# A change to a kernel

A Trainium2 kernel in Tile. Each change is traced through the code before it is run; then its result is given, and at the end why.

## The inputs

From the reference program:

~~~python
D_MODEL = 1024
BATCH = 1
SEQ = 1024
DEPTH = 1
D_MIX = D_MODEL
D_MLSTM = D_MIX // 2
N_MLSTM_HEADS = 4
MLSTM_HEAD_DIM = D_MLSTM // N_MLSTM_HEADS
D_NA = D_MIX - D_MLSTM
N_NA_HEADS = 8
NA_HEAD_DIM = D_NA // N_NA_HEADS
GRID_W = 64
WIN_H_MAX = 8
WIN_W = 16
CHUNK = 128
CONV_W = 3
N_GATE = 4 * N_MLSTM_HEADS
D_FF = 4 * D_MODEL
D_PLE = 256
RMS_EPS = 1e-6
SPLITS = (D_MLSTM, D_MLSTM, D_MLSTM, D_MLSTM, N_GATE, D_NA, D_NA, D_NA)
D_IN_PROJ = sum(SPLITS)
kernel_name = "hybrid_mlstm_natten_block"
_first_inputs = setup_inputs
_narrow_inputs = setup_inputs
~~~

The reference program's inputs, by name, type and shape:

~~~text
x: float32 [1, 1024, 1024]
p: float32 [1, 1, 1024, 256]
norm1_g: float32 [1, 1024]
w_in: float32 [1, 1024, 3600]
conv_w: float32 [1, 3, 1024]
conv_b: float32 [1, 1024]
gate_b: float32 [1, 16]
mlstm_norm_g: float32 [1, 4, 128]
q_norm_g: float32 [1, 8, 64]
k_norm_g: float32 [1, 8, 64]
rpb: float32 [1, 8, 15, 31]
w_out: float32 [1, 1024, 1024]
norm2_g: float32 [1, 1024]
w_ff1: float32 [1, 1024, 4096]
w_ff2: float32 [1, 4096, 1024]
ple_norm_g: float32 [1, 1024]
w_ple_gate: float32 [1, 1024, 1024]
w_ple_up: float32 [1, 256, 1024]
~~~

## The kernel

This version passes the check below. Parts that the changes do not touch are left out, as marked.

~~~python
from contextlib import ExitStack, contextmanager
import numpy as np
import concourse.bacc as _bacc
import concourse.bass as bass
import concourse.tile as tile
from concourse import mybir
from concourse._compat import with_exitstack
from concourse.bass_utils import run_bass_kernel_spmd
F32 = mybir.dt.float32
F32R = mybir.dt.float32r
AF = mybir.ActivationFunctionType
ALU = mybir.AluOpType
PSUM = bass.MemoryType.PSUM
DRAM = bass.MemoryType.DRAM
P = 128
T = 1024
D = 1024
KT = 8
# ... lines 19 to 40 left out
FF = 4096
# ... lines 42 to 50 left out
def tile_block(ctx, tc, xT, pT, w_in, w_out, w_ff1, w_ff2, w_gate, w_up, vecs, gate_b, rpbp, con,
# ... lines 52 to 54 left out
    V, S, G, TE = nc.vector, nc.scalar, nc.gpsimd, nc.tensor
# ... lines 56 to 58 left out
    cp = ctx.enter_context(tc.tile_pool(name="cp", bufs=1))
    big = ctx.enter_context(tc.tile_pool(name="big", bufs=1))
    wp_ctx = tc.tile_pool(name="wp", bufs=2)
    wp = wp_ctx.__enter__()
    dr = ctx.enter_context(tc.tile_pool(name="dr", bufs=1, space=DRAM))
    pmm = ctx.enter_context(tc.tile_pool(name="pmm", bufs=3, space=PSUM))
    def utile(name):
        return big.tile([P, T], F32R, tag="u", bufs=16, name=name)
    def utile32(name):
        return big.tile([P, T], F32, tag="u", bufs=16, name=name)
    def htile(name, dt=F32):
        return big.tile([P, T], dt, tag="h", bufs=8, name=name)
# ... lines 71 to 86 left out
    Rb = cp.tile([P, T], F32, name="Rb")
# ... lines 88 to 93 left out
    zd = [dr.tile([P, FF // 256, T], F32, name=f"zd{i}") for i in range(3)]
    zd.append(dr.tile([P, FF // 256, 512], F32, name="zd3"))
# ... lines 96 to 100 left out
    def after(*names):
        with ExitStack() as st:
            for n in names:
                st.enter_context(tc.issue_after(mark[n]))
            yield
    def split(pool, raw, n, tag, name, bufs=None, act_hi=True, lo_eng=None, hl=None):
        hi, lo = hl or [pool.tile([P, n], F32R, tag=tag + x_, name=name + x_, bufs=bufs) for x_ in "hl"]
        if act_hi:
            mark["hi"] = S.activation(hi, raw, AF.Copy).ins
        else:
            V.tensor_copy(hi, raw)
        mark["lo"] = (lo_eng or V).tensor_tensor(lo, raw, hi.bitcast(F32), op=ALU.subtract).ins
        return hi, lo
    def load_w(src, kt, n, name, pool=None, tag="w", act_hi=True, inplace=False):
# ... lines 115 to 119 left out
        hl = (pool.tile([P, kt * n], F32R, tag=tag + "h", name=name + "h"), lo) if inplace else None
        hi, lo = split(pool, raw, kt * n, tag, name, act_hi=act_hi, hl=hl)
        v = lambda t: t.rearrange("p (k n) -> p k n", n=n)
        return v(hi), v(lo)
    def wview(w, k0, k1, c0, c1):
        return w[k0 * P : k1 * P, c0:c1].rearrange("(k p) n -> p k n", p=P)
    def passes(ahi, alo, bhi, blo):
        return ((ahi, bhi), (ahi, blo), (alo, bhi))
    def sumsq_to_rstd(acc, cols, name):
        n = len(cols)
        ps = mmps(name + "ps")
        for i in range(n):
            TE.matmul(ps[:, i : i + 1], acc[:, i * P : (i + 1) * P], ones[:, 0:1], start=True, stop=True)
        ms = cp.tile([P, KT], F32, tag="ms", name=name + "ms", bufs=2)
        mark["ms"] = V.tensor_scalar(ms[:, :n], ps[:, :n], 1.0 / D, EPS, op0=ALU.mult, op1=ALU.add).ins
        rs = cp.tile([P, KT], F32, tag="rs", name=name + "rs", bufs=2)
        mark["rs"] = G.tensor_tensor(rs[:, :n], ms[:, :n], mhalf[:, :n], op=ALU.pow).ins
        return rs
    def bcast_rstd(rs, cols, name, ps_=None):
        for i0 in range(0, len(cols), 4):
            pr = (ps_ or mmps)(f"{name}R{i0}")
            for i in range(i0, i0 + 4):
                TE.transpose(pr[:, (i - i0) * P : (i - i0 + 1) * P], rs[:, i : i + 1].broadcast_to([P, P]), ident)
            S.activation(Rb[:, cols[i0] * P : (cols[i0] + 4) * P], pr, AF.Copy)
    def sw_blocks(j, h1, h2, g1, g2, ta, tb, alloc, B, own, E_=None):
        def block(nm, src, g, E_=V):
# ... lines 146 to 153 left out
        b11, b12, b21, b22 = h1[:, 0:512], h1[:, 512:], h2[:, 0:512], h2[:, 512:]
        d1, t3, t2, t4 = ta[:, 0:512], ta[:, 512:], tb[:, 0:512], tb[:, 512:]
# ... lines 156 to 158 left out
        S.activation(t3, b12, AF.Copy, scale=g1)
        V.scalar_tensor_tensor(t3, b22, g2, t3, op0=ALU.mult, op1=ALU.subtract)
        V.scalar_tensor_tensor(t2, b11, g1, t3, op0=ALU.mult, op1=ALU.add)
# ... lines 162 to 164 left out
        G.tensor_tensor(d1, b12, b11, op=ALU.subtract)
        block("t3", t3, None)
        block("t1", d1, g1)
        V.scalar_tensor_tensor(t4, b21, g2, t2, op0=ALU.mult, op1=ALU.subtract)
        block("t4", t4, None, E_ or V)
    def sw_prep(nm, srcs, s1, E_, mid=None):
        raw = []
        for f in range(2):
            r = wp.tile([P, T], F32, tag="wr", name=f"{nm}_{f}r", bufs=3)
# ... lines 174 to 195 left out
    def sw_prods(nm, w, B, z, part, ps_, mid=None):
        pss = {}
        def prod(an, bn, js=range(4)):
            ps = pss.get(an)
            if ps is None:
                ps = pss[an] = ps_(f"{nm}_{an}_{bn}")
            elif js[-1] == 3:
                js = (3,)
            for j in js:
                for i, (x_, y_) in enumerate(passes(w[an][0][:, j], w[an][1][:, j], *B[bn, j])):
                    TE.matmul(ps, x_, y_, start=j == 0 and i == 0, stop=j == 3 and i == 2)
            return ps
        def add(o, a, b):
            mark["add"] = V.tensor_tensor(o, a, b, op=ALU.add).ins
        c11, c12, c21, u2 = z[0][:, 0:512], z[0][:, 512:], z[1][:, 0:512], z[1][:, 512:]
        if part == 2:
            for an, bn in (("11", "11"), ("12", "21"), ("s2", "t2"), ("s4", "22")):
                prod(an, bn, range(3))
        if part != 1:
            S.activation(u2, prod("11", "11"), AF.Copy)
            add(c11, u2, prod("12", "21"))
            add(u2, u2, prod("s2", "t2"))
        if part:
            add(c12, u2, prod("s4", "22"))
            add(u2, u2, prod("s3", "t3"))
            if mid:
                mid()
            add(c21, u2, prod("22", "t4"))
            p5 = prod("s1", "t1")
            add(c12, c12, p5)
            add(u2, u2, p5)
    nps = [0]
    def ps_mix(pool, tag):
        def ps_(name):
            nps[0] += 1
            return mmps(name) if nps[0] % 8 in (5, 6, 7) else pool.tile([P, 512], F32, tag=tag, name=name)
# ... lines 232 to 241 left out
    def tok_proj(c0, nm, evac, steps=None, inplace=False):
# ... lines 243 to 246 left out
    def tok_steps(ws, nm, evac):
        for j in range(KT):
# ... lines 249 to 255 left out
            t_ = pj.tile([P, 256], F32, tag="B", name=f"{nm}t{j}", bufs=3)
            evac(t_, ps[:, :256], j)
            yield
    def tok_halves(ws, nm, evac):
        pss = [(mmps(f"{nm}p{j}") if j > 4 else m0p.tile([P, 512], F32, tag="m0", name=f"{nm}p{j}"))[:, :256] for j in range(KT)]
# ... lines 261 to 268 left out
                    evac(pj.tile([P, 256], F32, tag="B", name=f"{nm}t{j}", bufs=3), ps, j)
# ... lines 270 to 283 left out
    with tc.tile_pool(name="m0", bufs=2) as m0:
# ... lines 285 to 292 left out
                raw = wp.tile([P, 2, 256], F32, tag="wr", name=f"g0r{k}", bufs=3)
# ... lines 294 to 298 left out
                    raw = wp.tile([P, KT, 16], F32, tag="wr", name="g0rg", bufs=3)
# ... lines 300 to 303 left out
            xr = wp.tile([P, T], F32, tag="wh", name=f"xr{k}")
# ... lines 305 to 320 left out
            prw = wp.tile([P, T], F32, tag="wr", name=f"praw{k}", bufs=3)
# ... lines 322 to 334 left out
        for e in range(8):
            up = htile(f"up{e}")
            es = slice(e * P, (e + 1) * P)
            for hf in range(2):
                hs = slice(hf * 512, (hf + 1) * 512)
# ... lines 340 to 345 left out
            ups.append(up)
# ... lines 347 to 351 left out
        def g0_mm(ps, k, j):
            js = slice(j * P, (j + 1) * P)
            for i, (a, b) in enumerate(passes(uhi[k][:, js], ulo[k][:, js], g0w[0][:, k], g0w[1][:, k])):
                TE.matmul(ps[:, :272], a, b, start=k == 0 and i == 0, stop=k == KT - 1 and i == 2)
        def v_evac(q):
            def evac(t_, ps, j):
                mark["ev"] = S.activation(t_, ps, AF.Copy, scale=rs1[:, j : j + 1]).ins
                nc.sync.dma_start(vd[j * P : (j + 1) * P, q * 256 : (q + 1) * 256], t_)
            return evac
        pss = [m0p.tile([P, 512], F32, tag="m0", name=f"tmp0_{j}") for j in range(5)]
        pss += [mmps(f"tmp0_{j}") for j in (5, 6)]
        for k in range(KT):
            for j in range(7):
                g0_mm(pss[j], k, j)
        rs1 = sumsq_to_rstd(acc, range(KT), "n1")
        pss.append(mmps("tmp0_7"))
        for k in range(KT):
            g0_mm(pss[7], k, 7)
        v1 = tok_proj(1280, "v1", v_evac(1), tok_halves)
        for j in range(8):
            v_evac(0)(pj.tile([P, 256], F32, tag="B", name=f"v0t{j}", bufs=3), pss[j][:, :256], j)
            V.scalar_tensor_tensor(gates[:, j, :], pss[j][:, 256:272], rs1[:, j : j + 1], gbb, op0=ALU.mult, op1=ALU.add)
        dump("rs1", rs1)
        dump("gates", gates)
    def run(it, n=None):
        for i, _ in enumerate(it):
# ... lines 378 to 380 left out
    with tc.tile_pool(name="pq", bufs=1) as pq:
        def t_alloc(nm, j):
            t_ = pq.tile([P, 2, 512], F32R, tag="b", bufs=16, name=f"u{nm}_{j}")
            return t_[:, 0], t_[:, 1]
        def t_blocks(j):
            xs = []
            for s in range(2):
                k = j + 4 * s
                xs.append(htile(f"x{k}"))
                nc.sync.dma_start(xs[s], xT[k * P : (k + 1) * P, :])
                for h_ in range(2):
                    hs = slice(h_ * 512, (h_ + 1) * 512)
                    B1[f"{s + 1}{h_ + 1}", j] = uhi[k][:, hs], ulo[k][:, hs]
            sw_blocks(j, xs[0], xs[1], vcol(V_G1, j), vcol(V_G1, j + 4), htile(f"ta{j}"), htile(f"tb{j}"), t_alloc, B1, False)
        def qk_prep(c):
            pr, na_ = int(ORD[c][1]), ORD[c][0] == "n"
            cols = [(2064 if na_ else 0) + 512 * i + pr * P for i in range(2)]
            s1 = pq.tile([P, 512], F32, tag="s1", name=f"s1q_{c}")
            return sw_prep(f"wq{c}", [wview(w_in, 0, 8, c0, c0 + P) for c0 in cols], s1, V if c == 0 else tuple(V if q in QKE[c] else G for q in range(4)))
        def finish_m(h, z, E_):
            for isk in range(2):
                t, r = 2 * h + isk, z[isk]
                E_.tensor_tensor(r, r, Rb, op=ALU.mult)
# ... lines 404 to 406 left out
                V.scalar_tensor_tensor(y[:, 1:T], r[:, 0 : T - 1], vcol(V_CW, ct * 3), y[:, 1:T], op0=ALU.mult, op1=ALU.add)
                V.scalar_tensor_tensor(y[:, 0 : T - 1], r[:, 1:T], vcol(V_CW, ct * 3 + 2), y[:, 0 : T - 1], op0=ALU.mult, op1=ALU.add)
                S.activation(r, y, AF.Sigmoid)
                if isk:
                    S.activation(y, y, AF.Copy, scale=P ** -0.5)
                G.tensor_tensor(y, y, r, op=ALU.mult)
# ... lines 413 to 416 left out
        def finish_n(pr, z, E_):
            for isk in range(2):
                t, r = 2 * pr + isk, z[isk]
                E_.tensor_tensor(r, r, Rb, op=ALU.mult)
# ... lines 421 to 424 left out
        def na_ssq(t):
            sq = na[t]
            pss = mmps(f"ns{t}")
            for c in range(8):
                TE.matmul(pss[:, c:16:8], sq[:, c * P : (c + 1) * P], blk[:, 0:P:64], start=True, stop=True)
            ms = cp.tile([P, 16], F32, tag="nms", name=f"nms{t}", bufs=8)
            V.tensor_scalar(ms, pss[:, 0:16], 1.0 / 64, EPS, op0=ALU.mult, op1=ALU.add)
            G.tensor_tensor(ms, ms, mhalf[:, 0:16], op=ALU.pow)
            na[t] = ms
        def tables():
            for cb in range(2):
                kw = KW[cb]
                tu = pq.tile([P, 960], F32, tag="tu", name=f"tu{cb}", bufs=1)[:, : 30 * kw].rearrange("p (a s b) -> p a s b", s=2, b=kw)
                G.memset(tu[:, 0, 0, 0:1], 0.0)
                co = C_CM + cb * KW[0]
                for i, b in enumerate((cb, 3 - cb)):
# ... lines 441 to 447 left out
                V.tensor_tensor(tf, tf, cn[:, None, co : co + kw].broadcast_to([P, 30, kw]), op=ALU.add)
# ... lines 449 to 454 left out
        def gate_math():
# ... lines 456 to 465 left out
            V.tensor_scalar(wv_, ab, 1.0, None, op0=ALU.add)
            V.reciprocal(rc_.rearrange("p d h c -> p (d h c)"), wv_.rearrange("p d h c -> p (d h c)"))
            e2 = sc_[0:P, 256:320].rearrange("p (d h c) -> p d h c", d=2, h=4)
            V.scalar_tensor_tensor(e2, wv_, -1.0, ab, op0=ALU.add, op1=ALU.subtract)
# ... lines 470 to 473 left out
            fl = lambda t_: t_.rearrange("p d h c -> p (d h c)")
# ... lines 475 to 477 left out
            TE.matmul(gps[:, 0:32], cn[:, C_TF : C_TF + P], lff[:, 0:32], start=True, stop=True)
            TE.matmul(gps[:, 32:64], cn[:, C_TB : C_TB + P], lff[:, 32:64], start=True, stop=True)
            TE.matmul(gps[:, 64:128], ones, lff, start=True, stop=True)
# ... lines 481 to 491 left out
            TE.transpose(gps2[:64, 0:P], aa, ident)
# ... lines 493 to 502 left out
            TE.matmul(gps3[:, 0:64], ones[0:64, :], dg, start=True, stop=True)
            TE.transpose(gps3[:, 64:128], cmx, ident[0:64, 0:64])
            maxa = sc_[0:P, 768:832]
            V.tensor_copy(maxa, gps3[:, 0:64])
            MP = gk["MP"]
            V.memset(MP, 0.0)
            for d_ in range(2):
                for h in range(4):
                    o = d_ * 32 + h * 8
                    if d_ == 0:
                        dst, s0, s1 = MP[:, o + 1 : o + 8], maxa[:, o : o + 7], bl[:, o : o + 7]
                    else:
                        dst = MP[:, o : o + 7][:, ::-1]
                        s0 = maxa[:, o + 1 : o + 8][:, ::-1]
                        s1 = bl[:, o + 1 : o + 8][:, ::-1]
                    V.tensor_tensor_scan(dst, s0, s1, 0.0, ALU.max, ALU.add)
# ... lines 519 to 530 left out
            V.tensor_tensor(enm, bcum, Mt, op=ALU.add)
# ... lines 532 to 536 left out
            TE.transpose(gps4[:, 0:P], MW, ident)
            MT_ = pj.tile([P, 256], F32, tag="B", name="MT_", bufs=3)[:, :P]
# ... lines 539 to 545 left out
        for j in range(4):
            with after("ld", "ms", "rs", "ev"):
                t_blocks(j)
        w = qk_prep(0)
        bcast_rstd(rs1, range(KT), "n1")
# ... lines 551 to 553 left out
        def finish_qk(c):
            (finish_m if ORD[c][0] == "m" else finish_n)(int(ORD[c][1]), zs.pop(c), G if c < 7 else V)
        tb = tables()
        def table_step(c):
            if c:
                with after("add", "ld"):
                    next(tb, None)
        for c in range(8):
            z = zs[c] = htile(f"zq{c}"), htile(f"zk{c}")
            sw_prods(f"q{c}", w, B1, z, 0, psq)
# ... lines 564 to 572 left out
            sw_prods(f"q{c}", w, B1, z, 1, psq)
# ... lines 574 to 592 left out
    def tab_load(n):
# ... lines 594 to 596 left out
        pool, tag, bufs = tabp[0] if n % TABS else (tb0, "tab0", 1)
# ... lines 598 to 607 left out
        G.memset(tab[bo : bo + 64, dead * 2 * kw : (dead + 4) * 2 * kw], NEG)
        tabs[n] = tab.rearrange("p (a s b) -> p s a b", s=2, b=kw)
    with tc.tile_pool(name="m1", bufs=2) as m1:
        heads = {}
        def mlstm_front(h):
# ... lines 613 to 618 left out
            G.memset(y[:, 0:1], 0.0)
            cs = lambda c: slice(c * P, (c + 1) * P)
            vh = m1.tile([P, 8, 130], F32, tag="vh", name=f"vh{h}")
            nc.sync.dma_start(vh[:, :, 0:P], vd[:, cs(h)].rearrange("(c p) e -> p c e", p=P))
            G.memset(vh[:, :, P:130], 1.0)
            Es, qw = [], []
            for d_ in range(2):
# ... lines 626 to 634 left out
                (G if h else V).tensor_tensor(mb, mb, msk[:, None, :].broadcast_to([P, 8, P]), op=ALU.add)
# ... lines 636 to 638 left out
                Es.append(mb)
                qw.append(w)
            heads[h] = y, vh, Es, qw, q, k
        def mlstm_front2(h):
            y, vh, Es, qw, q, k = heads[h]
            cs = lambda c: slice(c * P, (c + 1) * P)
            kt = m1.tile([P, 8, P], F32, tag="kt", name=f"kt{h}")
            for g in range(2):
                pt = m1p.tile([P, 4, P], F32, tag="t", name=f"pt{h}_{g}")
                for c in range(4):
                    TE.transpose(pt[:, c], k[:, cs(4 * g + c)], ident)
                S.activation(kt[:, 4 * g : 4 * g + 4], pt, AF.Copy)
                pS = m1p.tile([P, 4, P], F32, tag="s", name=f"pS{h}_{g}")
                for c in range(4):
                    TE.matmul(pS[:, c], k[:, cs(4 * g + c)], q[:, cs(4 * g + c)], start=True, stop=True)
# ... lines 654 to 657 left out
        def mlstm_sweeps(h):
            y, vh, Es, qw, kt = heads.pop(h)
# ... lines 660 to 663 left out
            for i in range(8):
# ... lines 665 to 669 left out
                for d_ in range(2):
# ... lines 671 to 673 left out
                    col = slice(o + c, o + c + 1)
                    nk = m1p.tile([P, 2, 129], F32, tag="num", name=f"num{h}_{d_}_{c}", bufs=3)
                    num, kv = nk[:, 0], nk[:, 1]
                    if i:
                        TE.matmul(num, qw[d_][:, c], C, start=True, stop=False)
                    pe_last = TE.matmul(num, Es[d_][:, c], vh[:, c, 0:129], start=i == 0, stop=True)
                    if i < 7:
                        wv = m1.tile([P, 129], F32, tag="wv", name=f"wv{h}_{d_}_{c}", bufs=3)
                        G.tensor_scalar(wv, vh[:, c, 0:129], wj[:, col], 1.0, op0=ALU.mult, op1=ALU.mult)
                        TE.matmul(kv, kt[:, c], wv, start=True, stop=True)
                        Cn = m1.tile([P, 129], F32, tag="C", name=f"C{h}_{d_}_{c}", bufs=4)
                        if i:
                            V.scalar_tensor_tensor(Cn, C, wpv[:, col], kv, op0=ALU.mult, op1=ALU.add)
# ... lines 687 to 693 left out
                    if c not in seen:
                        seen.add(c)
                        S.activation(hh[:, c], num[:, 0:P], AF.Copy, scale=den[:, 1:2])
                    else:
                        V.scalar_tensor_tensor(hh[:, c], num[:, 0:P], den[:, 1:2], hh[:, c], op0=ALU.mult, op1=ALU.add)
                        sq = m1.tile([P, P], F32, tag="hsq", name=f"hsq{h}_{c}", bufs=2)
                        S.activation(sq, hh[:, c], AF.Square, accum_out=ms[:, c : c + 1])
            V.tensor_scalar(ms, ms, 1.0 / P, EPS, op0=ALU.mult, op1=ALU.add)
            rs = m1.tile([P, 8], F32, tag="hrs", name=f"hrs{h}")
            G.tensor_tensor(rs, ms, mhalf[:, 0:8], op=ALU.pow)
            heads[-1 - h] = y, rs, hh
        def mlstm_finish(h):
            y, rs, hh = heads.pop(-1 - h)
# ... lines 707 to 709 left out
            for g in range(2):
                pt = m1p.tile([P, 4, P], F32, tag="t", name=f"py{h}_{g}")
                for c in range(4 * g, 4 * g + 4):
                    V.scalar_tensor_tensor(hh[:, c], hh[:, c], rs[:, c : c + 1], ogs[:, c], op0=ALU.mult, op1=ALU.mult)
                    TE.transpose(pt[:, c - 4 * g], hh[:, c], ident)
                S.activation(y[:, g * 512 : (g + 1) * 512], pt.rearrange("p c l -> p (c l)"), AF.Copy, scale=vcol(V_NG, h))
            y_m.append(y)
            dump(f"y{h}", y)
        nat = {}
        def unit_order(t_, rb):
            v = t_.rearrange("p (b r c i) -> p b c r i", b=2, r=8, c=4)[:, rb]
            return v[:, :, ::-1, ::-1]
        uo = lambda t_: t_.rearrange("p c (r i) -> p c r i", i=16)
        def rstd_rows(t, half):
            ps = mmps(f"nb{t}_{half}")
            for i in range(4):
                c = 4 * half + i
                for s in range(2):
                    col = na[t][:, 8 * s + c : 8 * s + c + 1].broadcast_to([P, 64])
                    TE.matmul(ps[64 * s : 64 * s + 64, i * P : (i + 1) * P], col, ident, start=True, stop=True)
            return ps
        def normed(t, raw, half):
            hs = slice(half * 512, (half + 1) * 512)
            gcol = vcol(V_KG, t // 2) if t % 2 else qgs[:, t // 2 : t // 2 + 1]
            V.scalar_tensor_tensor(raw[:, hs], raw[:, hs], gcol, rstd_rows(t, half), op0=ALU.mult, op1=ALU.mult)
        def k_part(pr, raw, kh, kl, half):
            hs = slice(half * 512, (half + 1) * 512)
            normed(2 * pr + 1, raw, half)
            S.activation(kh[:, hs], raw[:, hs], AF.Copy)
            yield
            V.tensor_tensor(kl[:, hs], raw[:, hs], kh[:, hs].bitcast(F32), op=ALU.subtract)
        def q_part(pr, raw, qh, ql, rb):
            normed(2 * pr, raw, rb)
            S.activation(uo(qh), unit_order(raw, rb), AF.Copy)
# ... lines 744 to 749 left out
        def q_views(t_):
            return [t_[:, i * 512 : (i + 1) * 512].rearrange("p (c l) -> p c l", l=P) for i in range(2)]
        def natten_first():
            kr, qr = raw_load(1, wp, "wr", 3), raw_load(0, wp, "wr", 3)
# ... lines 754 to 788 left out
        with after("tk"):
# ... lines 790 to 794 left out
    with tc.tile_pool(name="m2", bufs=2) as m2, tc.tile_pool(name="m2p", bufs=2, space=PSUM) as m2p:
# ... lines 796 to 801 left out
        g3 = lambda t_: t_.rearrange("p (r c) -> p r c", c=64)
        heads2 = (slice(0, 64), slice(64, 128))
        tabp.append((m2, "tab", TABS - 1))
        scs, sms, pts, pvs, vws, ys = {}, {}, {}, {}, {}, {}
        def scores(n):
# ... lines 807 to 809 left out
            ks = (slice(None), slice(rb * 4, rb * 4 + 12), slice(KC0[cb], KC0[cb] + kw))
            scs[n] = [m2p.tile([P, 12, kw], F32, tag="sc", name=f"sc{n}_{s}") for s in range(2)]
            for i, (a, b) in enumerate(passes(qh, ql, kh, kl)):
                for s, hp in enumerate(heads2):
                    TE.matmul(scs[n][s], a[hp, cb], g3(b[hp])[ks], start=i == 0, stop=i == 2)
        def exps(n):
            tab = tabs.pop(n)
            for s, sc in enumerate(scs.pop(n)):
# ... lines 818 to 820 left out
                V.tensor_tensor_reduce(pb, sc.rearrange("p a b -> p (a b)"), tab[:, s], -1.0, -NEG, ALU.add, ALU.min, st[:, 0:1])
# ... lines 822 to 826 left out
        def norm(n, s):
            pb, st = sms[n, s]
            if s:
                G.tensor_scalar(pb, pb, st[:, 2:3], 1.0, op0=ALU.mult, op1=ALU.mult)
            else:
                S.activation(pb, pb, AF.Copy, scale=st[:, 2:3])
        def transposes(n):
            kw = geom(n)[3]
            pts[n] = []
            for s in range(2):
                pb = sms.pop((n, s))[0]
                pt = m2p.tile([P, 3, P], F32, tag="pt", name=f"pt{n}_{s}")
                for j in range(3):
                    TE.transpose(pt[: 4 * kw, j], pb[:, j * 4 * kw : (j + 1) * 4 * kw], ident)
                pts[n].append(pt)
        def pt_copy(n, s):
            kw = geom(n)[3]
            pT = m2.tile([P, 3, P], F32, tag="pT", name=f"pT{n}_{s}", bufs=4)
            if s:
                S.activation(pT[: 4 * kw], pts[n][s][: 4 * kw], AF.Copy)
# ... lines 847 to 849 left out
        def values(n):
# ... lines 851 to 853 left out
            pv, pT = pvs[pr, rb], pts.pop(n)
            for j in range(3):
                for s in range(2):
                    e0 = s * 64
                    TE.matmul(pv[e0 : e0 + 64, cb], vws[pr][: 4 * kw, cb, rb + j, e0 : e0 + 64], pT[s][: 4 * kw, j],
                              start=j == 0, stop=j == 2)
        def values_out(n, lo):
# ... lines 861 to 864 left out
            if not lo:
                if rb == 0:
                    ys[pr] = utile(f"yh{4 + pr}"), utile(f"yl{4 + pr}")
                S.activation(unit_order(ys[pr][0], rb), pv4, AF.Copy)
            else:
                ya, yb = ys[pr]
                V.tensor_tensor(unit_order(yb, rb), pv4, unit_order(ya, rb).bitcast(F32), op=ALU.subtract)
                if rb:
                    yhi.append(ya)
                    ylo.append(yb)
                    dump(f"yb{pr}", ya.bitcast(F32))
        def out_part(e, half, ks, wh, wl, ps_):
            hs = slice(half * 512, (half + 1) * 512)
            ps = ps_(f"op{ks[0]}_{e}_{half}")
            for n, k in enumerate(ks):
                for i, (a, b) in enumerate(passes(wh[:, n], wl[:, n], yhi[k][:, hs], ylo[k][:, hs])):
                    TE.matmul(ps, a, b, start=n == 0 and i == 0, stop=n == len(ks) - 1 and i == 2)
                    yield
            V.tensor_tensor(hres[e][:, hs], hres[e][:, hs], ps, op=ALU.add)
        def w_raw(es, ks):
            raw = wp.tile([P, T], F32, tag="wr", name=f"wo{ks[0]}_{es[0]}r", bufs=3)[:, : len(ks) * len(es) * P]
            nc.sync.dma_start(raw.rearrange("p (k n) -> p k n", k=len(ks)), wview(w_out, ks[0], ks[-1] + 1, es[0] * P, (es[-1] + 1) * P))
            return raw
        def w_split(raw, es, ks):
            h_, l_ = split(wp, raw, raw.shape[1], "w", f"wo{ks[0]}_{es[0]}")
            return [t_.rearrange("p (k n) -> p k n", k=len(ks)) for t_ in (h_, l_)]
# ... lines 891 to 893 left out
        def out_proj(es, ks, ps_, w):
            for n, e in enumerate(es):
                for half in range(2):
                    yield from out_part(e, half, ks, w[0][:, :, n * P : (n + 1) * P], w[1][:, :, n * P : (n + 1) * P], ps_)
        def y_split(h):
            a, b = utile(f"yh{h}"), utile(f"yl{h}")
            S.activation(a, y_m[h], AF.Copy)
            V.tensor_tensor(b, y_m[h], a.bitcast(F32), op=ALU.subtract)
            yhi.append(a)
            ylo.append(b)
        JOBS = [((e, e + 1), ks) for ks in (range(0, 4), range(4, 7)) for e in (0, 2, 4)]
        raws, ws_, done, cur = {}, {}, [0], [0]
        def fill_jobs():
            for i, (es, ks) in enumerate(JOBS):
# ... lines 908 to 910 left out
                for _ in out_proj(es, ks, mmps, ws_.pop(i)):
# ... lines 912 to 914 left out
        def job_weights():
            i = cur[0] + 1
            if done[0] >= 12 and i in raws and i not in ws_:
                ws_[i] = w_split(raws.pop(i), *JOBS[i])
# ... lines 919 to 924 left out
        def m2q(pr, rb):
            return [m2.tile([P, 512], F32R, tag="q" + x_, name=f"q{x_}{pr}_{rb}").rearrange("p (c l) -> p c l", l=P) for x_ in "hl"]
        krs, qrs, late = {}, {}, []
        def k_tiles(pr):
            mk = utile if pr == 1 else (lambda n_: htile(n_, F32R)) if pr == 3 else lambda n_: m2.tile([P, T], F32R, tag=n_[:2], name=n_, bufs=1)
            nat[pr] = [mk(f"kh{pr}"), mk(f"kl{pr}"), None, None]
        def prep(n):
            pr, u = divmod(n, 8)
            if pr and u == 1:
                late.append(q_part(pr, qrs.pop(pr), *nat[pr][3], 1))
            if pr == 3:
                return
            if u in (3, 4):
                late.append(k_part(pr + 1, krs[pr + 1], nat[pr + 1][0], nat[pr + 1][1], u - 3))
            if u == 5:
                late.append(q_part(pr + 1, qrs[pr + 1], *nat[pr + 1][2], 0))
# ... lines 941 to 953 left out
        with tc.manual_schedule():
# ... lines 955 to 963 left out
            for n in range(NU):
# ... lines 965 to 976 left out
                prep(n)
# ... lines 978 to 987 left out
                if n + 1 < NU:
                    recip(n + 1, 0)
                    norm(n + 1, 0)
                pt_copy(n, 0)
                if n + 1 < NU:
                    recip(n + 1, 1)
                    norm(n + 1, 1)
                if n:
                    values_out(n - 1, True)
                if n < 1:
                    run(nv1, 1)
                if n >= NJ:
                    fill(FILLB[n // 8])
                if 3 <= n < 7:
                    y_split(n - 3)
                if n == 6:
                    ws_[0] = w_split(raws.pop(0), *JOBS[0])
                job_weights()
                if n in (1, 4, 6):
                    j = {1: 0, 4: 1, 6: 2}[n]
                    raws[j] = w_raw(*JOBS[j])
                if n in (4, 5, 6, 7, 9, 10):
                    out_res({4: 0, 5: 1, 6: 2, 7: 3, 9: 4, 10: 5}[n])
            values(NU - 1)
            values_out(NU - 1, False)
            values_out(NU - 1, True)
            for _ in fills:
                job_weights()
    tb0_ctx.__exit__(None, None, None)
    pj_ctx.__exit__(None, None, None)
    NC_ = FF // 256
    NB = 17
    ffp_ctx = tc.tile_pool(name="ffp", bufs=5, space=PSUM)
    ffp = ffp_ctx.__enter__()
    ps_ = ps_mix(ffp, "ff")
    with tc.tile_pool(name="ff1", bufs=1) as ff1:
        B = {}
        nb = [0]
        def b_alloc(nm):
# ... lines 1027 to 1035 stand in the diff
            (h21, h22, hi), (l21, l22, lo) = b_alloc(f"2h_{j}"), b_alloc(f"2l_{j}")
            S.activation(hi, h2, AF.Copy, scale=g2)
            V.scalar_tensor_tensor(lo, h2, g2, hi.bitcast(F32), op0=ALU.mult, op1=ALU.subtract)
            B["21", j], B["22", j] = (h21, l21), (h22, l22)
# ... lines 1040 to 1046 stand in the diff
            V.scalar_tensor_tensor(t2, b11, g1, t3, op0=ALU.mult, op1=ALU.add)
            V.scalar_tensor_tensor(t4, b21, g2, t2, op0=ALU.mult, op1=ALU.subtract)
            (h2_, h4_, hi), (l2_, l4_, lo) = b_alloc(f"th_{j}"), b_alloc(f"tl_{j}")
            S.activation(hi, tb, AF.Copy)
            V.tensor_tensor(d1, b12, b11, op=ALU.subtract)
            V.tensor_tensor(lo, tb, hi.bitcast(F32), op=ALU.subtract)
            B["t2", j], B["t4", j] = (h2_, l2_), (h4_, l4_)
            hi, lo, _ = b_alloc(f"t3_{j}")
            S.activation(hi, t3, AF.Copy)
            V.tensor_tensor(lo, t3, hi.bitcast(F32), op=ALU.subtract)
            B["t3", j] = hi, lo
            hi, lo, _ = b_alloc(f"t1_{j}")
            S.activation(hi, d1, AF.Copy, scale=g1)
            mark["t1"] = V.scalar_tensor_tensor(lo, d1, g1, hi.bitcast(F32), op0=ALU.mult, op1=ALU.subtract).ins
            B["t1", j] = hi, lo
        def squares():
            sq = utile32("sq2")
            for k in range(KT):
                for half in range(2):
                    hs = slice(half * 512, (half + 1) * 512)
# ... lines 1067 to 1094 stand in the diff
        PQ = nc.sync
        sk, dv = {}, []
        def w2raw(i, c, rows, e0, e1, pool, tag, bufs):
            raw = pool.tile([P, T], F32, tag=tag, name=f"w2r{i}_{c}", bufs=bufs)
            n = e1 - e0
            for s, f in enumerate(rows):
                nc.sync.dma_start(raw[:, s * n : (s + 1) * n], w_ff2[f * P : (f + 1) * P, e0:e1])
            return raw
        def w2_blocks(i, c):
            wr = wp, "wr", 3
            if i == 0:
                ev = w2raw("e", c, (2 * c,), 0, D, ff2, "gh", 4)
                od = w2raw("o", c, (2 * c + 1,), 0, D, ff2, "gl", 4)
                a11, a21, a12, a22 = ev[:, 0:512], ev[:, 512:], od[:, 0:512], od[:, 512:]
                sk[c] = utile32(f"sk{c}")
                s1, s3 = sk[c][:, 0:512], sk[c][:, 512:]
                V.tensor_tensor(s1, a21, a22, op=ALU.add)
                V.tensor_tensor(s3, a11, a21, op=ALU.subtract)
                G.tensor_tensor(a21, s1, a11, op=ALU.subtract)
                G.tensor_tensor(a22, a12, a21, op=ALU.subtract)
                hl = wp.tile([P, T], F32R, tag="wh", name=f"w2h0_{c}"), wp.tile([P, T], F32R, tag="wl", name=f"w2l0_{c}")
                for s, src in enumerate((a22, a21)):
                    ss = slice(s * 512, (s + 1) * 512)
                    S.activation(hl[0][:, ss], src, AF.Copy)
                    V.tensor_tensor(hl[1][:, ss], src, hl[0][:, ss].bitcast(F32), op=ALU.subtract)
                return hl
            if i == 1:
                src = sk.pop(c)
            elif i == 2:
                src = w2raw(i, c, (2 * c + 1, 2 * c), 0, 512, *wr)
            else:
                src = w2raw(i, c, (4 * c + 1, 4 * c + 3), 512, D, *wr)
            return split(wp, src, T, "w", f"w2_{i}_{c}")
        def zsplit(raw, hi, lo, src):
            nc.sync.dma_start(raw, src)
            S.activation(hi, raw, AF.Copy)
            dv.append(V.tensor_tensor(lo, raw, hi.bitcast(F32), op=ALU.subtract).ins)
            return hi, lo
        def products(c, w, part):
            if part != 1:
                zt[c] = utile32(f"z{c}_0"), utile32(f"z{c}_1")
            sw_prods(f"p{c}", w, B, zt[c], part, ps_)
        def finish(c):
            z = zt.pop(c)
            for z_ in z:
                V.scalar_tensor_tensor(z_, z_, 0.0, Rb, op0=ALU.max, op1=ALU.mult)
                S.activation(z_, z_, AF.Square)
            b11, b12, b21, b22 = z[0][:, 0:512], z[0][:, 512:], z[1][:, 0:512], z[1][:, 512:]
            z_put(c, 2, 1, b11)
            z_put(c, 2, 0, b21)
            z_blocks(c, b12, b22, b11, b21)
        def z_put(c, i, s, src):
            (PQ if (i, s) in ((0, 1), (1, 1), (1, 0), (3, 0)) else nc.scalar).dma_start(zd[i][:, c, s * 512 : (s + 1) * 512], src)
        def z_blocks(c, b12, b22, b11, b21):
            tz = utile32(f"tz{c}")
            t3, t2 = tz[:, 0:512], tz[:, 512:]
            put = lambda i, s, src: z_put(c, i, s, src)
            put(0, 0, b22)
            G.tensor_tensor(t3, b22, b12, op=ALU.subtract)
            G.tensor_tensor(t2, t3, b11, op=ALU.add)
            put(0, 1, t2)
            put(1, 1, t3)
            G.tensor_tensor(b12, b12, b11, op=ALU.subtract)
            put(1, 0, b12)
            G.tensor_tensor(b21, b21, t2, op=ALU.subtract)
            put(3, 0, b21)
        def out_w(es, ks):
            return w_split(w_raw(es, ks), es, ks)
        def relu2(z, hs):
            V.scalar_tensor_tensor(z, z, 0.0, Rb[:, hs], op0=ALU.max, op1=ALU.mult)
            S.activation(z, z, AF.Square)
        w4 = out_w(range(6), (7,))
        w5 = out_w((6, 7), range(4))
        run(out_proj(range(6), (7,), ps_, w4))
        out_res(6)
        out_res(7)
        own_blocks(0)
# ... lines 1172 to 1229 stand in the diff
               "P5": ((0, 1), (1, 1)), "P6": ((0, 1), (1, 0), (1, 1)), "P7": ((1, 0), (1, 1))}
        def zload(i, c):
            t_ = [ff2.tile([P, T], dt, tag=x_, name=f"{x_}{i}_{c}") for x_, dt in (("zr", F32), ("zh", F32R), ("zl", F32R))]
            return zsplit(*t_, zd[i][:, 2 * c : 2 * c + 2].rearrange("p c t -> p (c t)") if i == 3 else zd[i][:, c])
        def step(i, c):
            with tc.issue_after(dv[-LAG]):
                return zload(i, c), w2_blocks(i, c)
        ev = []
        def ff2_sweep(i, nxt, names, ops, between, nadd):
            ps = {(n, e): ps_(f"f2_{n}_{e}") for n in names for e in range(4)}
            nst = NC_ // 2 if i == 3 else NC_
            for c in range(nst):
                (zh, zl), (wh, wl) = ops[c] if c < len(ops) else step(i, c)
                for s in range(2):
                    ss = slice(s * 512, (s + 1) * 512)
                    n = names[s % len(names)]
                    st, sp = c == 0 and (s == 0 or len(names) == 2), c == nst - 1 and (s == 1 or len(names) == 2)
                    for e in range(4):
                        es = slice(s * 512 + e * P, s * 512 + (e + 1) * P)
                        for k, (a, b) in enumerate(passes(wh[:, es], wl[:, es], zh[:, ss], zl[:, ss])):
                            pe_last = TE.matmul(ps[n, e], a, b, start=st and k == 0, stop=sp and k == 2)
                for _ in range(min(nadd, len(ev))):
                    add_h(*ev.pop(0), G if i == 3 and len(ev) % 2 else V)
                if i == 3 and LA <= len(ops) == c + 1 < nst:
                    ops.append(step(i, c + 1))
                with after("hi", "lo") if i == 3 and c >= AFT else ExitStack():
                    for f_, *a_ in between.get(c, ()):
                        f_(*a_)
            ops = early3 if nxt == 3 else [step(nxt, 0)] if nxt is not None else None
            for k, n in enumerate(names):
                for e in range(4):
                    src = ps[n, e]
                    if len(ADD[n]) > 1:
                        src = ff2.tile([P, 512], F32, tag=("gp", "up", "sq", "acc")[e], name=f"ev{n}_{e}")
                        S.activation(src, ps[n, e], AF.Copy)
                        ev.extend((t, r, e, src) for r, t in ADD[n])
                    else:
                        add_h(ADD[n][0][1], ADD[n][0][0], e, src)
            ev.sort(key=lambda a_: (-a_[0], a_[2], (a_[:2] == (0, 1), a_[2]))[SRT])
            return ops, pe_last
        def add_h(t, r, e, src, eng=V):
            o = hres[4 * r + e][:, t * 512 : (t + 1) * 512]
            eng.tensor_tensor(o, o, src, op=ALU.add)
# ... lines 1273 to 1276 left out
        def g_split(j, t=None):
            if j not in GH:
                GH[j] = (ff2.tile([P, T], F32R, tag="gh", name=f"gh{j}", bufs=4) if j < 4 else utile(f"gh{j}")), utile(f"gl{j}")
            hs = slice(0, T) if t is None else slice(t * 512, (t + 1) * 512)
            hi, lo = (t_[:, hs] for t_ in GH[j])
            g = vcol(V_G3, j)
            S.activation(hi, hres[j][:, hs], AF.Copy, scale=g)
            V.scalar_tensor_tensor(lo, hres[j][:, hs], g, hi.bitcast(F32), op0=ALU.mult, op1=ALU.subtract)
        def sumsq3(r, t, j):
# ... lines 1286 to 1288 left out
            else:
                sq = f512("up" if (r, t) != (1, 0) else "sq", f"sq3_{t}_{r}_{j}")
                S.activation(sq, half(r, t, j), AF.Square)
                G.tensor_tensor(acc3[t], acc3[t], sq, op=ALU.add)
        graw, gw, gups = {}, {}, {}
        def g_load(e):
            graw[e] = wp.tile([P, T], F32, tag="wr", name=f"wg{e}r", bufs=3)
            nc.sync.dma_start(graw[e].rearrange("p (k n) -> p k n", n=P), wview(w_gate, 0, 8, e * P, (e + 1) * P))
        def g_weights(e):
            gw[e] = [t_.rearrange("p (k n) -> p k n", n=P) for t_ in split(wp, graw.pop(e), T, "w", f"wg{e}_")]
# ... lines 1299 to 1301 left out
        def g_unit(e, t, q0=0, n=512):
            cs = slice(t * 512 + q0, t * 512 + q0 + n)
            ps = ps_(f"g{e}_{t}_{q0}")[:, :n]
            for k in range(KT):
                for i, (x_, y_) in enumerate(passes(gw[e][0][:, k], gw[e][1][:, k], GH[k][0][:, cs], GH[k][1][:, cs])):
                    TE.matmul(ps, x_, y_, start=k == 0 and i == 0, stop=k == KT - 1 and i == 2)
            return ps, cs
        def g_out(e, ps, cs, E_):
            n = cs.stop - cs.start
            z = f512("gp" if e % 2 else "sq", f"z{e}_{cs.start}")[:, :n]
            V.tensor_tensor(z, ps, Rb[:, cs], op=ALU.mult)
            S.activation(z, z, AF.Sigmoid)
            E_.tensor_tensor(z, z, gups[e][:, cs], op=ALU.mult)
            E_.tensor_tensor(hres[e][:, cs], hres[e][:, cs], z, op=ALU.add)
            nc.sync.dma_start(outT[e * P : (e + 1) * P, cs], hres[e][:, cs])
        op, _ = ff2_sweep(2, 0, ("P2", "P1"), pre, {}, 0)
        op, _ = ff2_sweep(0, 1, ("P3", "P6"), op, {}, 2)
        early3, u_tile = [], utile
        def early(c):
            utile = u_tile if c < 3 else lambda n: ff2.tile([P, T], F32R, tag="gl", name=n, bufs=4)
            with tc.issue_after(dv[-LAG]):
                z = zsplit(ff2.tile([P, T], F32, tag="zr", name=f"zr3_{c}"), utile(f"zh3_{c}"), utile(f"zl3_{c}"),
                           zd[3][:, 2 * c : 2 * c + 2].rearrange("p c t -> p (c t)"))
                raw = w2raw(3, c, (4 * c + 1, 4 * c + 3), 512, D, wp, "wr", 3)
                early3.append((z, split(wp, raw, T, "w", f"w2_3_{c}", hl=(utile(f"w2_3_{c}h"), utile(f"w2_3_{c}l")))))
        op, _ = ff2_sweep(1, 3, ("P5", "P7"), op, {EC + ES * c: [(early, c)] for c in range(NE)}, 1)
# ... lines 1328 to 1334 left out
        _, pe_last = ff2_sweep(3, None, ("P4",), op, between, 4)
# ... lines 1336 to 1349 left out
        held = []
        for e, t in [(0, 1), (1, 1), (0, 0), (1, 0)] + [(e, t) for e in range(2, 8) for t in (1, 0)]:
# ... lines 1352 to 1356 left out
            held.append((e, *g_unit(e, t), G if t else V))
            if e == 0:
                rs3 = sumsq_to_rstd(acc3[t], hc[t], f"n3_{t}")
                continue
            if e == 1:
                bcast_rstd(rs3, hc[t], f"n3_{t}")
                if t == 0:
                    g_weights(2)
            while held:
                g_out(*held.pop(0))
# ... lines 1367 to 1397 left out
def _pack(x, p, norm1_g, w_in, conv_w, conv_b, gate_b, mlstm_norm_g, q_norm_g, k_norm_g, rpb,
          w_out, norm2_g, w_ff1, w_ff2, ple_norm_g, w_ple_gate, w_ple_up):
# ... lines 1400 to 1406 left out
    return {
        "xT": C(a(x)[0].T), "pT": C(a(p)[0, 0].T), "w_in": C(a(w_in)[0]), "w_out": C(a(w_out)[0]),
        "w_ff1": C(a(w_ff1)[0]), "w_ff2": C(a(w_ff2)[0]), "w_gate": C(a(w_ple_gate)[0]),
# ... lines 1410 to 1424 left out
~~~

## The check

Each version is built for the chip and then run in the instruction-level simulator with its race detector on. The run must end, and the outputs must be finite and agree with the reference within bounds. A version can fail by a data race, a semaphore race, a deadlock, NaN or inf, wrong values, a read of memory that it has not written, or a refusal by the build. The simulator fills memory that was never written with NaN and refuses most reads of bytes that still belong to an earlier tile. Tile gives a tile its slot at its first write; tiles of one tag take their slots in the order in which the code first writes them, while other ready work may be reordered; a deadlock over slots is found when the kernel is built.

## Change 1, to the kernel above

~~~diff
--- before.py
+++ after.py
@@ -1027,9 +1027,10 @@
             nb[0] += 1
             t_ = ff1.tile([P, T], F32R, tag="b", bufs=NB, name=f"b{nm}") if nb[0] <= NB else utile(f"b{nm}")
             return t_[:, 0:512], t_[:, 512:], t_
+        t11 = [b_alloc(f"11_{j}") for j in range(4)]
         def own_blocks(j):
             h1, h2, g1, g2 = hres[j], hres[j + 4], vcol(V_G2, j), vcol(V_G2, j + 4)
-            hi, lo, _ = b_alloc(f"11_{j}")
+            hi, lo, _ = t11[j]
             S.activation(hi, h1[:, 0:512], AF.Copy, scale=g1)
             V.scalar_tensor_tensor(lo, h1[:, 0:512], g1, hi.bitcast(F32), op0=ALU.mult, op1=ALU.subtract)
             B["11", j] = hi, lo
@@ -1040,7 +1041,7 @@
         def sum_blocks(j):
             h1, h2, g1, g2 = hres[j], hres[j + 4], vcol(V_G2, j), vcol(V_G2, j + 4)
             b11, b12, b21, b22 = h1[:, 0:512], h1[:, 512:], h2[:, 0:512], h2[:, 512:]
-            ta, tb = utile32(f"ta{j}_"), utile32(f"tb{j}_")
+            ta, tb = (utile32(f"ta{j}_"), utile32(f"tb{j}_")) if j else (Rb, wp.tile([P, T], F32, tag="wr", name="tb0_", bufs=3))
             d1, t3, t2, t4 = ta[:, 0:512], ta[:, 512:], tb[:, 0:512], tb[:, 512:]
             S.activation(t3, b12, AF.Copy, scale=g1)
             V.scalar_tensor_tensor(t3, b22, g2, t3, op0=ALU.mult, op1=ALU.subtract)
@@ -1067,28 +1068,47 @@
                     S.activation((sq if k else Rb)[:, hs], hres[k][:, hs], AF.Square)
                     if k:
                         (V if half else G).tensor_tensor(Rb[:, hs], Rb[:, hs], sq[:, hs], op=ALU.add)
-        def plain_w(nm):
-            w = {}
-            for f in range(2):
-                r = wp.tile([P, T], F32, tag="wr", name=f"{nm}_{f}r", bufs=3)
-                nc.sync.dma_start(r.rearrange("p (k n) -> p k n", n=P), wview(w_ff1, 0, 8, f * P, (f + 1) * P))
-                w[f] = [t_.rearrange("p (k n) -> p k n", n=P) for t_ in split(wp, r, T, "w", f"{nm}_{f}")]
-            return w
+        def plain_w(nm, f, hl=None):
+            r = wp.tile([P, T], F32, tag="wr", name=f"{nm}_{f}r", bufs=3)
+            nc.sync.dma_start(r.rearrange("p (k n) -> p k n", n=P), wview(w_ff1, 0, 8, f * P, (f + 1) * P))
+            return [t_.rearrange("p (k n) -> p k n", n=P) for t_ in split(wp, r, T, "w", f"{nm}_{f}", hl=hl)]
         def plain(nm, w, B1_, B2_, order, z):
-            pss = [ps_(f"{nm}_{f}") for f in range(2)]
+            pss = [ps_(f"{nm}_{f}") for f in range(len(w))]
             for n, ks in enumerate(order):
-                for f in range(2):
+                for f in range(len(w)):
                     for k in ks:
                         b = B1_[k] if k < 4 else B2_[k - 4]
                         for i, (x_, y_) in enumerate(passes(w[f][0][:, k], w[f][1][:, k], *b)):
                             TE.matmul(pss[f], x_, y_, start=n == 0 and k == ks[0] and i == 0,
                                       stop=n == len(order) - 1 and k == ks[-1] and i == 2)
-            for f in range(2):
+            for f in range(len(w)):
                 S.activation(z[f], pss[f], AF.Copy)
+        def first_prods(nm, w, z):
+            c11, c12, c21, u2 = z[0][:, 0:512], z[0][:, 512:], z[1][:, 0:512], z[1][:, 512:]
+            names = (("11", "11"), ("12", "21"), ("s4", "22"), ("s2", "t2"), ("s3", "t3"), ("22", "t4"), ("s1", "t1"))
+            ps = {an: ps_(f"{nm}_{an}_{bn}") for an, bn in names}
+            def part(an, bn, j):
+                for i, (x_, y_) in enumerate(passes(w[an][0][:, j], w[an][1][:, j], *B[bn, j])):
+                    TE.matmul(ps[an], x_, y_, start=j == 0 and i == 0, stop=j == 3 and i == 2)
+            for an, bn in names[:3]:
+                for j in range(4):
+                    part(an, bn, j)
+            for j in range(4):
+                for an, bn in names[3:]:
+                    part(an, bn, j)
+            add = lambda o, a, b: V.tensor_tensor(o, a, b, op=ALU.add)
+            S.activation(u2, ps["11"], AF.Copy)
+            add(c11, u2, ps["12"])
+            add(u2, u2, ps["s2"])
+            add(c12, u2, ps["s4"])
+            add(u2, u2, ps["s3"])
+            add(c21, u2, ps["22"])
+            add(c12, c12, ps["s1"])
+            add(u2, u2, ps["s1"])
         def prep(c, mid=None):
             s1 = ff1.tile([P, 512], F32, tag="s1", name=f"s1_{c}")
             return sw_prep(f"w1_{c}", [wview(w_ff1, 0, 8, (2 * c + f) * P, (2 * c + f + 1) * P) for f in range(2)],
-                           s1, V if c < 2 else G, mid)
+                           s1, V if c < 4 else G, mid)
         def ff2_early(c):
             return zsplit(utile32(f"zr2_{c}"), utile(f"zh2_{c}"), utile(f"zl2_{c}"), zd[2][:, c]), w2_blocks(2, c)
         zt = {}
@@ -1172,58 +1192,78 @@
         w4 = out_w((6, 7), range(4, 8))
         run(out_proj((6, 7), range(4), ps_, w5))
         own_blocks(1)
+        sum_blocks(0)
         last = out_proj((6, 7), range(4, 8), ps_, w4)
         run(last, 25)
         own_blocks(2)
-        w = plain_w("w1p")
+        wp0 = [plain_w("w1p", 0)]
         run(last)
         own_blocks(3)
+        wp0.append(plain_w("w1p", 1))
         h0, h1_ = slice(0, 512), slice(512, T)
         bs = lambda nm: [B[nm, j] for j in range(4)]
-        z0 = utile32("z0a")
-        plain("p0a", w, bs("11"), bs("21"), ((0, 4), (1, 5), (2, 6), (3, 7)), (z0[:, h1_], z0[:, h0]))
-        nc.sync.dma_start(zd[2][:, 0], z0)
-        for j in range(2):
-            sum_blocks(j)
-        w = prep(1)
-        for j in range(2, 4):
-            sum_blocks(j)
+        def first_half(c, w):
+            z0 = utile32(f"z{c}a")
+            plain(f"p{c}a", w, bs("11"), bs("21"), ((0, 4), (1, 5), (2, 6), (3, 7)), (z0[:, h1_], z0[:, h0]))
+            nc.sync.dma_start(zd[2][:, c], z0)
+        sum_blocks(1)
+        first_half(0, wp0)
+        wp1 = [plain_w("w1p", f, (utile(f"w1ph{f}"), utile(f"w1pl{f}"))) for f in (2, 3)]
+        sum_blocks(2)
+        first_half(1, wp1)
         with after("t1"):
-            squares()
+            w = prep(2)
+        sum_blocks(3)
+        zt[2] = utile32("z2_0"), utile32("z2_1")
+        first_prods("p2", w, zt[2])
+        with after("t1"):
+            w = prep(3)
+            with after("lo"):
+                squares()
         for e in range(8):
             dump(f"h1_{e}", hres[e])
-        for c in range(1, NC_):
+        def second_half(c):
+            zb, z0 = utile32(f"z{c}c"), utile32(f"z{c}d")
+            nc.sync.dma_start(z0, zd[2][:, c])
+            for i, hs in enumerate((h0, h1_)):
+                plain(f"p{c}b{i}", [wq.pop(0)], b12, bs("22"), ((4, 5, 6, 7), (0, 1, 2, 3)), (zb[:, hs],))
+                if (c, i) != (1, 1) and len(wq) < 2 and wn:
+                    wq.append(plain_w("w1q", wn.pop(0)))
+                relu2(zb[:, hs], h1_)
+            z_blocks(c, zb[:, h0], zb[:, h1_], z0[:, h1_], z0[:, h0])
+        for c in range(3, NC_):
             products(c, w, 0)
-            if c == 2:
+            if c == 4:
                 rs2 = sumsq_to_rstd(Rb, range(KT), "n2")
             if c == NC_ - 1:
                 b12 = []
                 for j in range(4):
-                    hi, lo, _ = b_alloc(f"12_{j}")
+                    hi, lo, _ = [ff1.tile([P, T], F32R, tag="b", bufs=NB, name=f"b12_{j}")[:, sl] for sl in (h0, h1_, slice(0, T))]
                     S.activation(hi, hres[j][:, h1_], AF.Copy, scale=vcol(V_G2, j))
                     V.scalar_tensor_tensor(lo, hres[j][:, h1_], vcol(V_G2, j), hi.bitcast(F32), op0=ALU.mult, op1=ALU.subtract)
                     b12.append((hi, lo))
             def spread():
                 bcast_rstd(rs2, range(KT), "n2")
-                finish(1)
-            sw_prods(f"p{c}", w, B, zt[c], 1, ps_, spread if c == 2 else None)
-            w = prep(c + 1) if c + 1 < NC_ else plain_w("w1q")
-            if c > 1:
+                finish(2)
+                finish(3)
+            sw_prods(f"p{c}", w, B, zt[c], 1, ps_, spread if c == 4 else None)
+            if c + 1 < NC_:
+                w = prep(c + 1)
+            else:
+                wn = [2, 3]
+                wq = [plain_w("w1q", f) for f in range(2)]
+            if c > 3:
                 finish(c)
-            if c == 3:
-                z0 = utile32("z0b")
-                nc.sync.dma_start(z0, zd[2][:, 0])
+            if c in (5, 6):
+                z0 = utile32(f"z{c - 5}b")
+                nc.sync.dma_start(z0, zd[2][:, c - 5])
                 for hs in (h0, h1_):
                     relu2(z0[:, hs], h0)
-                nc.sync.dma_start(zd[2][:, 0], z0)
+                nc.sync.dma_start(zd[2][:, c - 5], z0)
         pre = [ff2_early(0)]
-        zb, z0 = utile32("z0c"), utile32("z0d")
-        plain("p0b", w, b12, bs("22"), ((4, 5, 6, 7), (0, 1, 2, 3)), (zb[:, h0], zb[:, h1_]))
-        nc.sync.dma_start(z0, zd[2][:, 0])
+        second_half(0)
+        second_half(1)
         pre += [ff2_early(1), ff2_early(2)]
-        for hs in (h0, h1_):
-            relu2(zb[:, hs], h1_)
-        z_blocks(0, zb[:, h0], zb[:, h1_], z0[:, h1_], z0[:, h0])
     with tc.tile_pool(name="ff2", bufs=2) as ff2:
         acc3 = {}
         ADD = {"P1": ((0, 0), (0, 1), (1, 0), (1, 1)), "P2": ((0, 0),), "P3": ((0, 1),), "P4": ((1, 0),),
~~~

### Trace

1. Hunks in order.
- `t11 = [b_alloc(f"11_{j}") ...]` is hoisted; `own_blocks` takes `t11[j]`. Tag "b", 17 buffers, overflow into tag "u".
- `sum_blocks(0)` uses `Rb` as `ta` and a "wr" tile as `tb`.
- `plain_w` makes one weight at a time, optionally into given tiles. `plain` takes one or two weights. `first_prods` opens seven PSUM tiles. `prep` uses V up to c = 3.
- The order of `own_blocks`, `sum_blocks` and weight loads changes. Chunks 0 and 1 now take the plain path, chunk 2 takes `first_prods`, and the loop starts at 3.
- `rs2` and `spread` move to c == 4, and `spread` calls `finish(2)` and `finish(3)`. `b12` moves from `b_alloc` to tag "b". `second_half` replaces the tail.

2. Count of "b" allocations, since `nb[0] <= NB` with NB = 17 decides the tag. `t11` takes 1 to 4. `own_blocks(0)` allocates `2h_0`, `2l_0`: 5, 6. `own_blocks(1)`: 7, 8. `sum_blocks(0)` allocates `th`, `tl`, `t3`, `t1`: 9 to 12. `own_blocks(2)`: 13, 14. `own_blocks(3)`: 15, 16. `sum_blocks(1)`: `th_1` is 17, then `tl_1`, `t3_1`, `t1_1` go to `utile`. `sum_blocks(2)` and `sum_blocks(3)` send four each to `utile`. Total 28, of which 17 lie in "b" and 3 + 4 + 4 = 11 lie in "u".

3. Is `Rb` free as scratch in `sum_blocks(0)`? Its printed earlier readers are `E_.tensor_tensor(r, r, Rb, ...)` in the first projection phase, and its next writer is `squares()`, which is placed after. Tile tracks both orders. Every half of `ta` and `tb` is written before it is read: `t3` by the ACT copy, `t2` and `t4` by V, `d1` by V. The `hi` copy of `tb` comes after t2 and t4 are written. The inputs `hres[0]` and `hres[4]` are complete before this call, because ks 7 for e 0 to 5 has been run. This closes.

4. `own_blocks(2)` reads `hres[6]`. `run(last, 25)`: each half gives 4 × 3 = 12 yields, so the 25th resume has passed both additions for e = 6. The line is unchanged and its arithmetic holds. `own_blocks(3)` follows `run(last)`.

5. Weight slots "wh"/"wl", two each. At `plain_w("w1p", 0)` the `w5` pair has had its last matmul issued and `w4` still serves `last`. The second `plain_w` comes after `run(last)`, so it takes the `w4` slots. "wr" has three slots: `tb0_` is short-lived and the raws die after their split. No cycle there. `wp1` uses four "u" tiles: `w1ph2`, `w1pl2`, `w1ph3`, `w1pl3`, freed after `first_half(1, wp1)`.

6. PSUM in `first_prods`: seven `ps_` calls. Among eight consecutive counts three go to `pmm` (3 buffers) and five to `ffp` (5 buffers), so seven live tiles fit. Each has its own bank, with `start` at j == 0, i == 0 and `stop` at j == 3, i == 2. The additions read at most one PSUM input each, which the Trainium skill's PSUM page requires. Algebra: u2 = p11, c11 = p11 + p12, u2 += s2, c12 = u2 + s4, u2 += s3, c21 = u2 + p22, then s1 into c12 and u2. That equals `sw_prods`.

7. Now the "u" slots, 16 in all (`tag="u", bufs=16` for both `utile` and `utile32`). The y tiles fill them until `last` ends; after that they are free. Peak around `sum_blocks(2)`: B tiles 3 + 4 = 7, wp1 4, ta/tb 2 make 13, with `z0a` 14 at most. `sum_blocks(3)`: B 11, ta/tb 2, `z1a` 1 make 14. Both fit.

8. `zt[2]` holds two: 13 live. `squares` adds `sq2`, transient. c = 3: `products(3, w, 0)` allocates `z3_0`, `z3_1`: 11 + 2 + 2 = 15. Is anything finished at c = 3? `spread if c == 4 else None` gives None, and `if c > 3: finish(c)` is false. So z2 and z3 stay live.

9. c = 4: `products(4, w, 0)` creates `z4_0`, `z4_1` and writes both in part 0: `S.activation(u2, ...)` first writes `z4_1`, `add(c11, u2, ...)` first writes `z4_0`. `z4_1` makes 16, `z4_0` would be 17. Which of the 16 could be released first?
- The 11 B tiles are read again by the products of c = 4 and on to c = 15 (t2, t4, t3, t1 all appear in `sw_prods`).
- `z3` is read by `finish(3)`, which comes after `finish(2)`.
- `z2` is read by `finish(2)`, inside `spread`, which `sw_prods(..., 1, ps_, spread ...)` calls after the additions of part 1.
- `z4_1` feeds its own additions.

10. Could the scheduler bring `finish(2)` ahead? Its arithmetic needs `Rb` from `rs2`, not z4. But `z_blocks` ends the use of z2 with `G.tensor_tensor(b21, b21, t2, ...)` and `put(3, 0, b21)`. `t2` is half of `tz2 = utile32(...)`, another "u" tile, first written after `z4_0` in code order, and tiles of one tag are first written in that order. z2's other tile holds b11 and b12; b12 is subtracted after `t2` is formed, and b11 is an input of `t2`. So both z2 tiles wait on `tz2`, `tz2` stands behind `z4_0`, and `z4_0` waits for a release from z2. The cycle is closed.

11. A check of the count against the earlier form. There the loop started at 1: at c = 2 the B tiles were 11 (12 own + 16 sum − 17), z1 and z2 made 15, and `tz1` in `finish(1)` made exactly 16. That fits the buffer count to the tile. The change holds one more z pair at the same point with no "u" slot gained: moving `ta0`/`tb0` off "u" helps only early, and moving `b12` to "b" helps only at c = 15. Omitted `sw_prep` lines could only add users of "u", not remove these.

12. Remaining places. `b12` tiles at c = 15 take "b" slots once the "11" tiles have had their last read in part 0 of c = 15; nothing reads "11" later, so that would fit. In `second_half`, `wq` goes [0, 1] → pop 0, append 2 → pop 1, append 3 → pop 2 → pop 3, so each unit has its weights. The `zd[2]` read-modify-write at c = 5 and 6 precedes the read in `second_half`.

13. Weighing: the rest of the data flow looks sound, with legal operands and ordered reuse. The only fault met is tag "u" at c = 4, where 17 tiles must be live in 16 slots and the next first write in the tag stands behind the blocked one. It holds on every schedule and should be met when the kernel is built, before any value exists. The forecast is a slot deadlock.

Verdict before the run: it deadlocks (chance of passing: 5 in 100).

### Result

The version deadlocked.

~~~text
DeadlockException: Deadlock detected!
Tile b12_0_8876 (needed by I-8879, InstActivation from kernel.py::1242) is waiting for a slot of tag 'b' of pool 'ff1' (bufs=17); all of that tag's slots are held by b11_0_6470, b11_1_6471, b11_2_6472, b11_3_6473, b2h_0_6552, b2h_1_6620, b2h_2_6672, b2h_3_6710, b2l_0_6553, b2l_1_6621, b2l_2_6673, b2l_3_6711, bt1_0_6637, bt3_0_6634, bth_0_6629, bth_1_6726, btl_0_6630.
Tile z4_0_7199 (needed by I-7228, InstTensorTensor from kernel.py::209) is waiting for a slot of tag 'u' of pool 'big' (bufs=16); all of that tag's slots are held by bt1_1_6734, bt1_2_6817, bt1_3_6913, bt3_1_6731, bt3_2_6814, bt3_3_6910, bth_2_6809, bth_3_6905, btl_1_6727, btl_2_6810, btl_3_6906, z2_0_6916, z2_1_6917, z3_0_7073, z3_1_7074, z4_1_7200.
Tile p5_s2_t2_7428 (needed by I-7429, InstMatmult from kernel.py::206) is waiting for a slot of tag 'ff' of pool 'ffp' (bufs=5); all of that tag's slots are held by p4_12_21_7215, p4_22_t4_7328, p4_s2_t2_7229, p4_s3_t3_7270, p4_s4_22_7256.
Tile w1_5_dh_7378 (needed by I-7380, InstActivation from kernel.py::109) is waiting for a slot of tag 'wh' of pool 'wp' (bufs=2); all of that tag's slots are held by w1_5_bh_7370, w1_5_ch_7374.
Tile w1_7_1r_7651 (needed by I-7652, InstDMACopy from kernel.py::174) is waiting for a slot of tag 'wr' of pool 'wp' (bufs=3); all of that tag's slots are held by w1_6_0r_7500, w1_6_1r_7502, w1_7_0r_7649.
Tile s1_6_7499 (needed by I-7508, InstTensorTensor from kernel.py::185) is waiting for a slot of tag 's1' of pool 'ff1' (bufs=1); all of that tag's slots are held by s1_5_7357.
If the tiles on a line above must be live at the same time, raise bufs= for their tag or give some of them another tag.
  line 1461, in kernel: with tile.TileContext(nc) as tc:
~~~

## Trying a fix

Steps 8 to 10 found it: `z4_0` waits on tag 'u', whose 16 slots hold eleven B tiles, `z2`, `z3` and `z4_1`. A repair must finish `z2` and `z3` before chunk 4 writes; after part 1 of c == 3, `tz2` needs only a sixteenth slot.

~~~diff
--- before.py
+++ after.py
@@ -1234,6 +1234,4 @@
         for c in range(3, NC_):
             products(c, w, 0)
-            if c == 4:
-                rs2 = sumsq_to_rstd(Rb, range(KT), "n2")
             if c == NC_ - 1:
                 b12 = []
@@ -1243,9 +1241,5 @@
                     V.scalar_tensor_tensor(lo, hres[j][:, h1_], vcol(V_G2, j), hi.bitcast(F32), op0=ALU.mult, op1=ALU.subtract)
                     b12.append((hi, lo))
-            def spread():
-                bcast_rstd(rs2, range(KT), "n2")
-                finish(2)
-                finish(3)
-            sw_prods(f"p{c}", w, B, zt[c], 1, ps_, spread if c == 4 else None)
+            sw_prods(f"p{c}", w, B, zt[c], 1, ps_)
             if c + 1 < NC_:
                 w = prep(c + 1)
@@ -1253,5 +1247,9 @@
                 wn = [2, 3]
                 wq = [plain_w("w1q", f) for f in range(2)]
-            if c > 3:
+            if c == 3:
+                rs2 = sumsq_to_rstd(Rb, range(KT), "n2")
+                bcast_rstd(rs2, range(KT), "n2")
+                finish(2)
+            if c > 2:
                 finish(c)
             if c in (5, 6):
~~~

Eleven B tiles, `z2` and `z3` make 15, and `tz2` takes the sixteenth slot once `sq2` is released. `squares` may wait on weights of chunk 3, so the norm stands after all products of that chunk and cannot block them through PSUM order. The other waits in the message look like consequences. What remains is a second fault hidden in the tail or in values; a pass is likely. Chance of passing: 80 in 100.

The patched version passed the check.

The patched version passed the build and the simulator, though it was not run on a chip. The patch cures the fault and keeps the change's new path; it gives up the chunk of delay before `finish(2)` and the placement inside part 1. "must finish `z2` and `z3`" is too strong: with `z2` alone finished, 11 + 2 + 2 = 15, and `tz3` is the sixteenth. That `squares` may wait on chunk 3's weights rests on left-out `sw_prep` lines.

## Why change 1 failed

The deciding rule is Tile's, as the check states it: a slot is given at the first write, and tiles of one tag are first written in code order. A tile whose release needs a later tile of the same tag therefore cannot make room for an earlier one. Before the change, `spread` ran at c = 2, so two pairs at most were unfinished when the first scratch tile was written.

On a chip. The build stops while the instructions are being ordered, so no program exists and nothing reaches a chip.

The trace in hindsight. The forecast was right, and steps 9 and 10 reached the real cause; step 2's split of 17 and 11 matches the holders. Step 9 is false where it says `spread` is called "after the additions of part 1": `mid()` runs after two of the five, before `add(c21, ...)`. Both points lie behind the blocked write, so the cycle stands. The result settles what step 11 left open about left-out users: the holders of tag 'u' include no tile from omitted lines. Step 7 is false where it says that the y tiles fill tag "u" until `last` ends: those of k 0 to 3 are last read by the run with `w5`, before `last`. The counts that follow it are of a later point and do not rest on this. Step 12 expected b12 to fit once the "11" tiles retire; the patched version keeps that allocation and passes, so its line in the message was a consequence. Step 12's reason is false all the same: the list comprehension calls `ff1.tile` once per slice, so `hi` and `lo` lie in separate tiles and eight `b12` tiles are written. The four "11" slots hold only half of them; the others need slots of the five `th`, `tl`, `t3` and `t1` tiles in tag "b", whose last reads are in part 1 of c = 15. No second fault showed.

To carry over. When a change delays the step that retires tiles of a tag, or adds live tiles to it, count the live tiles at each later first write, including the scratch tile that the retiring step itself needs.
